# A change to a kernel

A Trainium2 kernel in Tile. Each change is traced through the code before it is run; then its result is given, and at the end why.

## The inputs

From the reference program:

~~~python
D_MODEL = 2048
BATCH = 1
SEQ = 256
DEPTH = 1
MIX_WIDTH = D_MODEL
ATTN_HEAD_DIM = 128
ATTN_WIDTH = MIX_WIDTH // 2
ATTN_HEADS = ATTN_WIDTH // ATTN_HEAD_DIM
MOBA_BLOCK = 256
MOBA_TOPK = 3
MOBA_QCHUNK = 32
REL_BUCKETS = 32
REL_MAX_DIST = 128
SSM_WIDTH = MIX_WIDTH - ATTN_WIDTH
SSM_HEAD_DIM = 64
SSM_HEADS = SSM_WIDTH // SSM_HEAD_DIM
SSM_GROUPS = 2
SSM_HEADS_PER_GROUP = SSM_HEADS // SSM_GROUPS
SSM_STATE = 128
SSM_CONV = 4
SSM_CHUNK = 128
SSM_CONV_CH = SSM_WIDTH + 2 * SSM_GROUPS * SSM_STATE
IN_COLS = 3 * ATTN_WIDTH + SSM_WIDTH + SSM_CONV_CH + SSM_HEADS
FFN_HIDDEN = 256 * (-(-8 * D_MODEL // (3 * 256)))
FFN_CONV = 3
NORM_EPS = 1e-6
NEG = -1e30
kernel_name = 'hybrid_moba_ssd_convffn'
_drawn_inputs = setup_inputs
def setup_inputs(seed: int = 0) -> dict:
    key = jax.random.key(seed)
    ks = jax.random.split(key, 18)
    f32 = jnp.float32
    def normal(k, shape, scale):
        return jax.random.normal(k, shape, f32) * scale
    def gain(k, width):
        return 1.0 + normal(k, (DEPTH, width), 0.02)
    x = normal(ks[0], (BATCH, SEQ, D_MODEL), 1.0)
    rel_bias = normal(ks[1], (REL_BUCKETS, ATTN_HEADS), 0.5)
    ln_mix_pre = gain(ks[2], D_MODEL)
    w_in = normal(ks[3], (DEPTH, D_MODEL, IN_COLS), D_MODEL ** -0.5)
    ssm_conv_w = normal(ks[4], (DEPTH, SSM_CONV, SSM_CONV_CH), SSM_CONV ** -0.5)
    ssm_conv_b = normal(ks[5], (DEPTH, SSM_CONV_CH), 0.02)
    dt0 = jnp.exp(jax.random.uniform(ks[6], (DEPTH, SSM_HEADS), f32, math.log(1e-3), math.log(1e-1)))
    dt_bias = dt0 + jnp.log(-jnp.expm1(-dt0))
    a_log = jnp.log(jax.random.uniform(ks[7], (DEPTH, SSM_HEADS), f32, 1.0, 16.0))
    d_skip = 1.0 + normal(ks[8], (DEPTH, SSM_HEADS), 0.1)
    ssm_norm_w = gain(ks[9], SSM_WIDTH)
    w_out = normal(ks[10], (DEPTH, MIX_WIDTH, D_MODEL), MIX_WIDTH ** -0.5)
    ln_mix_post = gain(ks[11], D_MODEL)
    ln_ffn_pre = gain(ks[12], D_MODEL)
    w_ffn_up = normal(ks[13], (DEPTH, D_MODEL, 2 * FFN_HIDDEN), D_MODEL ** -0.5)
    ffn_conv_w = normal(ks[14], (DEPTH, FFN_CONV, 2 * FFN_HIDDEN), FFN_CONV ** -0.5)
    ffn_conv_b = normal(ks[15], (DEPTH, 2 * FFN_HIDDEN), 0.02)
    w_ffn_down = normal(ks[16], (DEPTH, FFN_HIDDEN, D_MODEL), FFN_HIDDEN ** -0.5)
    ln_ffn_post = gain(ks[17], D_MODEL)
    return {'x': x, 'rel_bias': rel_bias, 'ln_mix_pre': ln_mix_pre, 'w_in': w_in,
            'ssm_conv_w': ssm_conv_w, 'ssm_conv_b': ssm_conv_b, 'dt_bias': dt_bias, 'a_log': a_log,
            'd_skip': d_skip, 'ssm_norm_w': ssm_norm_w, 'w_out': w_out, 'ln_mix_post': ln_mix_post,
            'ln_ffn_pre': ln_ffn_pre, 'w_ffn_up': w_ffn_up, 'ffn_conv_w': ffn_conv_w,
            'ffn_conv_b': ffn_conv_b, 'w_ffn_down': w_ffn_down, 'ln_ffn_post': ln_ffn_post}
def setup_inputs(seed=0):
    import zlib
    import numpy as np
    out = dict(_drawn_inputs(seed))
    spreads = {}
    factors = {'ssm_norm_w': 3.671,
     'ln_mix_post': 3.532,
     'ln_ffn_pre': 3.511,
     'ffn_conv_b': 3.477,
     'ln_ffn_post': 4.892}
    for name, (base, spread) in spreads.items():
        noise = np.random.default_rng([zlib.crc32(name.encode()), seed]).standard_normal(out[name].shape)
        drawn = base * np.exp(spread * noise) if base else spread * noise
        out[name] = jnp.asarray(drawn.astype(out[name].dtype))
    for name, factor in factors.items():
        out[name] = (out[name] * factor).astype(out[name].dtype)
    return out
~~~

## The kernel

This version passes the check below. Parts that the changes do not touch are left out, as marked.

~~~python
from contextlib import ExitStack
import numpy as np
import concourse.bass as bass
import concourse.tile as tile
from concourse import mybir
from concourse._compat import with_exitstack
F32 = mybir.dt.float32
F32R = mybir.dt.float32r
I32 = mybir.dt.int32
BF16 = mybir.dt.bfloat16
AF = mybir.ActivationFunctionType
ALU = mybir.AluOpType
AX = mybir.AxisListType
PSUM = bass.MemoryType.PSUM
DRAM = bass.MemoryType.DRAM
P = 128
D = 2048
S = 256
NT = S // P
KT = D // P
H = 8
SH = 16
SG = 2
FF = 5632
NF = FF // P
HALF = NF // 2
EPS = 1e-6
NEG = -1e30
QSCALE = 128.0 ** -0.5
UE = 1024
RELW = 384
RAWB = 4
SPLB = 4
WARM = 16
C3 = 88 + 24
PIECES = [(0, 256, 0), (1664, 2048, 1), (256, 640, 0), (640, 1152, 0), (1152, 1664, 0)]
V_MIXPOST, V_FFNPRE, V_FFNPOST, V_HEADS = 0, D, 2 * D, 3 * D
def f32(ap):
    return ap.bitcast(F32)
class Weights:
    def __init__(self, nc, pool, units):
        self.nc, self.pool, self.units = nc, pool, units
        self.fetched, self.ready, self.place = 0, [], {}
    def split(self, raw, hi, lo, i, s):
        nc = self.nc
        nc.sync.dma_start(out=raw[:, s], in_=self.units[i][:, s])
        nc.scalar.copy(hi[:, s], raw[:, s])
        nc.vector.tensor_tensor(lo[:, s], raw[:, s], f32(hi[:, s]), op=ALU.subtract)
    def tiles(self, i):
        raw = self.pool.tile([P, UE], F32, name="raw", tag="raw", bufs=RAWB)
        if i in self.place:
            hi, lo = self.place[i]
        else:
            hi, lo = (self.pool.tile([P, UE], F32R, name="w" + n, tag="w" + n, bufs=SPLB)
                      for n in ("hi", "lo"))
        self.ready.append((hi, lo))
        return raw, hi, lo, i
    def begin(self, n):
        self.fetched = n
        return [self.tiles(i) for i in range(n)]
    def fetch(self):
        while self.fetched < len(self.units):
            i = self.fetched
            self.fetched += 1
            self.split(*self.tiles(i), slice(0, UE))
            if i not in self.place:
                return
    def take(self):
        while not self.ready:
            self.fetch()
        return self.ready.pop(0)
@with_exitstack
def decoder_layer(ctx, tc, x, xT, win, wdt, wout, wup, wdown, relb, vec, cols, mconv, fconv,
                  consts, onehot, out):
    nc = tc.nc
    ctx.enter_context(nc.allow_non_contiguous_dma(reason="overlapping rows of the bias table"))
    pers = ctx.enter_context(tc.tile_pool(name="pers", bufs=1))
    wp = ctx.enter_context(tc.tile_pool(name="wp", bufs=1))
    acc = ctx.enter_context(tc.tile_pool(name="acc", bufs=4, space=PSUM))
    msc = ctx.enter_context(tc.tile_pool(name="msc", bufs=4, space=PSUM))
    aux = nc.gpsimd.dma_start
    def row_bcast(off, n):
        return bass.AP(tensor=vec.tensor, offset=vec.offset + off, ap=[[0, P], [1, n]])
    def psum(name):
        return msc.tile([P, 512], F32, name=name, tag="m")
    def tok(t):
        return slice(t * P, (t + 1) * P)
    def chunk(c):
        return slice(c * 512, (c + 1) * 512)
    def rsqrt(a, meanwhile=None):
        w = a.shape[-1]
        y, q, r = (pers.tile([P, w], F32, name="rs" + n, tag=f"rs{n}{w}", bufs=4) for n in "yqr")
        nc.gpsimd.tensor_tensor(y, a, mhalf[:, :w], op=ALU.pow)
        if meanwhile:
            meanwhile()
        if w == 1:
            nc.vector.scalar_tensor_tensor(q, y, a, y, op0=ALU.mult, op1=ALU.mult)
        else:
            nc.vector.tensor_tensor(q, y, y, op=ALU.mult)
            nc.vector.tensor_tensor(q, q, a, op=ALU.mult)
        nc.vector.tensor_scalar(q, q, -0.5, 1.5, op0=ALU.mult, op1=ALU.add)
        nc.vector.tensor_tensor(r, y, q, op=ALU.mult)
        return r
    def mean_rsqrt(src, inv):
        w = src.shape[-1]
        a = pers.tile([P, w], F32, name="rsa", tag=f"rsa{w}", bufs=4)
        nc.vector.tensor_scalar(a, src, inv, EPS, op0=ALU.mult, op1=ALU.add)
        return rsqrt(a)
    def early_sum(parts):
        a, b = (pers.tile([P, 1], F32, name="es" + n, tag="es" + n, bufs=2) for n in "ab")
        nc.vector.tensor_reduce(a, parts, axis=AX.X, op=ALU.add)
        nc.vector.tensor_scalar(b, a, 1.0 / D, EPS, op0=ALU.mult, op1=ALU.add)
        return b
    def late_rsqrt(part, early, meanwhile):
        a = pers.tile([P, 1], F32, name="rsa", tag="rsa1", bufs=4)
        nc.vector.tensor_scalar(a, part, 1.0 / D, early, op0=ALU.mult, op1=ALU.add)
        return rsqrt(a, meanwhile)
    def along_tokens(dst, rs):
        ps = psum("prb")
        for t in range(NT):
            nc.tensor.transpose(ps[:, tok(t)], rs[t].to_broadcast([P, P]), ident)
        nc.scalar.copy(dst, ps[:, :S])
    junk = pers.tile([P, 512], F32, name="junk")
    def square_sum(dst, src):
        nc.scalar.activation(junk, src, AF.Square, accum_out=dst)
    def split_evac(dst, k, ts, ps):
        hi, lo = dst[:, k, 0, ts], dst[:, k, 1, ts]
        nc.scalar.copy(hi, ps)
        nc.vector.tensor_tensor(lo, ps, f32(hi), op=ALU.subtract)
    def split_scaled(dst, k, ts, src, w):
        hi, lo = dst[:, k, 0, ts], dst[:, k, 1, ts]
        nc.scalar.activation(hi, src, AF.Copy, scale=w)
        nc.vector.scalar_tensor_tensor(lo, src, w, f32(hi), op0=ALU.mult, op1=ALU.subtract)
    def cols_part(ps, w, aT, k, j):
        s = tok(j)
        nc.tensor.matmul(ps, w[0][:, s], aT[:, k, :, :], start=(k == 0), stop=False)
        end[0] = nc.tensor.matmul(ps[:, :S], w[1][:, s], aT[:, k, 0, :], start=False,
                                  stop=(k == KT - 1)).ins
    def cols_tok(ps, w, aT, k, j, t):
        s = tok(j)
        both = ps.rearrange("p (b c) -> p b c", b=2)[:, :, tok(t)]
        nc.tensor.matmul(both, w[0][:, s], aT[:, k, :, tok(t)], start=(t == 0 and k == 0),
                         stop=False)
        if t == NT - 1:
            nc.tensor.matmul(ps[:, :S], w[1][:, s], aT[:, k, 0, :], start=False,
                             stop=(k == KT - 1))
    def cols_sum(dst, ps):
        nc.scalar.copy(dst, ps[:, S:])
        nc.vector.tensor_tensor(dst, ps[:, :S], dst, op=ALU.add)
    pending, end = [], [None]
    def defer(units, fn, *args):
        pending.append([units, fn, args])
    def tick():
        ws.fetch()
        for p in pending:
            p[0] -= 1
        due = [p for p in pending if p[0] <= 0]
        pending[:] = [p for p in pending if p[0] > 0]
        for _, fn, args in due:
            with tc.issue_after(end[0]):
                fn(*args)
    def cols_tile(ps, aT):
        for u in range(2):
            w = ws.take()
            for j in range(8):
                cols_part(ps, w, aT, u * 8 + j, j)
            tick()
    def cols_first(pss, aT, after):
        for k in range(KT):
            w = ws.take()
            for i, ps in enumerate(pss):
                cols_part(ps, w, aT, k, i)
            tick()
            after(k)
    def cols_pair(pss, aT):
        w = [[ws.take() for _ in pss] for _ in range(2)]
        for t in range(NT):
            for u in range(2):
                for j in range(8):
                    for i, ps in enumerate(pss):
                        cols_tok(ps, w[u][i], aT, u * 8 + j, j, t)
                if t == NT - 1:
                    for _ in pss:
                        tick()
    def col_psum():
        return acc.tile([P, 512], F32, name="pa", tag="a")
    def chunk_psums():
        return [acc.tile([P, 512], F32, name="pa", tag="a") for _ in range(NT)]
    def rows_part(ps, w, aT, k0, t, first, last):
        for j in range(2):
            s = chunk(j)
            a, b = aT[:, k0 + j, 0, tok(t)], aT[:, k0 + j, 1, tok(t)]
            nc.tensor.matmul(ps, a, w[0][:, s], start=(first and j == 0), stop=False)
            nc.tensor.matmul(ps, a, w[1][:, s], start=False, stop=False)
            end[0] = nc.tensor.matmul(ps, b, w[0][:, s], start=False,
                                      stop=(last and j == 1)).ins
    def rows_chunk(pss, aT, kts, first=True, last=True, done=None):
        n = len(kts)
        for i in range(n):
            w = ws.take()
            for t in range(NT):
                rows_part(pss[t], w, aT, kts[i], t, first and i == 0, last and i == n - 1)
            tick()
        if done:
            for t in range(NT):
                done(t, pss[t])
    def rows_staggered(pss, aT, kts, done, late, first=True):
        n = len(kts) - 8
        for i in range(n):
            w = ws.take()
            for t in range(NT):
                rows_part(pss[t], w, aT, kts[i], t, first and i == 0, False)
            tick()
        tail = [ws.take() for _ in range(8)]
        for t, order in ((0, range(8)), (1, (4, 5, 6, 7, 0, 1, 2, 3))):
            for o, j in enumerate(order):
                rows_part(pss[t], tail[j], aT, kts[n + j], t, first and n == 0 and o == 0, o == 7)
                if t == 1:
                    if j >= 4:
                        tick()
                    if o in late:
                        late[o]()
            done(t, pss[t])
    ws = Weights(nc, wp, [win[i] for i in range(win.shape[0])]
                 + [wout[i] for i in range(wout.shape[0])]
                 + [w for half in range(2)
                    for w in [wup[half * 88 + i] for i in range(88)]
                    + [wdown[half * 44 + i] for i in range(44)]])
    cstt = pers.tile([P, 2 * P + SH], F32, name="cst")
    ident, tri = (cstt[:, i * P:(i + 1) * P] for i in range(2))
    fold = cstt[:2 * SH, 2 * P:]
    ones = tri[:, P - 1:P]
    cw = pers.tile([P, 40], F32, name="cw")
    lnm, lnf, nw = cw[:, :KT], cw[:, KT:2 * KT], cw[:, 2 * KT:]
    mhalf = pers.tile([P, 2], F32, name="mhalf")
    nc.vector.memset(mhalf, -0.5)
    warm = pers.tile([P, 2], F32, name="warm")
    nc.scalar.activation(warm, mhalf, AF.Exp)
    rbc = pers.tile([P, S], F32, name="rbc", tag="rbc", bufs=1)
    zero = pers.tile([P, S], BF16, name="zero")
    nc.vector.memset(zero, 0.0)
    idle = psum("idle")
    for _ in range(WARM):
        nc.tensor.matmul(idle[:, :S], zero[:, :P], zero, start=True, stop=True)
    hT = pers.tile([P, KT, 2, S], F32R, name="hT", tag="h", bufs=1)
    with ExitStack() as mctx:
        mx = mctx.enter_context(tc.tile_pool(name="mx", bufs=1))
        mT = mx.tile([P, KT, 2, S], F32R, name="mT")
        with ExitStack() as actx:
            ax = actx.enter_context(tc.tile_pool(name="ax", bufs=1))
            dr = actx.enter_context(tc.tile_pool(name="dr", bufs=1, space=DRAM))
            xr = pers.tile([P, KT, S], F32, name="xr", tag="mm", bufs=1)
            nc.scalar.dma_start(out=cw, in_=cols)
            def load_x(g, n):
                nc.sync.dma_start(out=xr[:, g:g + n, :], in_=xT[:, g:g + n, :])
                for k in range(g, g + n):
                    split_scaled(hT, k, slice(0, S), xr[:, k, :], lnm[:, k:k + 1])
            wdr = ax.tile([P, KT, SH], F32, name="wdr")
            wd = ax.tile([P, KT, 2 * SH], F32R, name="wd")
            hv = ax.tile([P, 3, SH], F32, name="hv")
            mch = ax.tile([P, 12, 5], F32, name="mch")
            rb = ax.tile([33, H], F32, name="rb")
            oh = ax.tile([33, RELW], F32, name="oh", tag="rel", bufs=1)
            xsq = pers.tile([P, NT, D], F32, name="xsq", tag="xt", bufs=1)
            ssx = ax.tile([P, NT], F32, name="ssx")
            def load_small():
                nc.sync.dma_start(out=wdr, in_=wdt)
                nc.scalar.copy(wd[:, :, :SH], wdr)
                nc.vector.tensor_tensor(wd[:, :, SH:], wdr, f32(wd[:, :, :SH]), op=ALU.subtract)
                for dst, src in ((hv, row_bcast(V_HEADS, 48)), (mch, mconv), (cstt, consts),
                                 (rb, relb), (oh, onehot)):
                    nc.sync.dma_start(out=dst, in_=src)
                nc.vector.tensor_scalar(mch, mch, 0.5, None, op0=ALU.mult)
                nc.scalar.activation(aneg, hv[:, 1, :], AF.Exp)
                nc.vector.tensor_scalar(aneg, aneg, -1.0, None, op0=ALU.mult)
            def load_rows(t):
                nc.sync.dma_start(out=xsq[:, t, :], in_=x[0, tok(t), :])
                nc.scalar.activation(xsq[:, t, :], xsq[:, t, :], AF.Square,
                                     accum_out=ssx[:, t:t + 1])
            rr = ax.tile([P, NT], F32, name="rr")
            rh = ax.tile([P, NT], F32, name="rh")
            aneg = ax.tile([P, SH], F32, name="aneg")
            def token_rms():
                nc.vector.tensor_copy(rr, mean_rsqrt(ssx, 1.0 / D))
                nc.vector.tensor_scalar(rh, rr, 0.5, None, op0=ALU.mult)
# ... lines 286 to 295 left out
            def after(k):
                if k % 2 == 0 and k < 10:
                    load_x(6 + k, 2)
                elif k == 5:
                    load_small()
                elif k in (7, 9):
                    load_rows((k - 7) // 2)
                elif k == 13:
                    token_rms()
# ... lines 305 to 311 left out
            dsb = ax.tile([2 * SH, S], F32, name="dsb")
            nc.scalar.copy(dsb, pd)
            def small(name):
                return ax.tile([P, NT, SH], F32, name=name)
            dts, adt, acs, nacs = (small(n) for n in ("dts", "adt", "acs", "nacs"))
            dec, eacs = (ax.tile([P, SH], F32, name=n) for n in ("dec", "eacs"))
            rows = pers.tile([P, NT, SG, 8, P], F32, name="rows", tag="mm", bufs=1)
            acsT = ax.tile([2 * SH, NT, P], F32R, name="acsT")
            foldr = ax.tile([2 * SH, SH], F32R, name="foldr")
# ... lines 321 to 342 left out
            def decays():
                pc = psum("pc").rearrange("p (i c) -> p i c", c=SH)
                for t in range(NT):
                    nc.tensor.matmul(pc[:, t, :], tri, adt[:, t, :], start=True, stop=True)
                nc.tensor.matmul(pc[:, 2, :], ones.to_broadcast([P, P]), adt[:, 0, :], start=True,
                                 stop=True)
                nc.vector.tensor_copy(acs, pc[:, :NT, :])
                nc.vector.tensor_scalar(nacs, acs, -1.0, None, op0=ALU.mult)
                nc.vector.tensor_tensor(dec, pc[:, 2, :], acs[:, 0, :], op=ALU.subtract)
                nc.scalar.activation(dec, dec, AF.Exp)
                nc.scalar.activation(eacs, acs[:, 1, :], AF.Exp)
            def decay_rows():
                both = ax.tile([P, NT, 2, SH], F32R, name="both")
                hi, lo = both[:, :, 0, :], both[:, :, 1, :]
                nc.vector.tensor_copy(hi, acs)
                nc.vector.tensor_tensor(lo, acs, f32(hi), op=ALU.subtract)
                nc.vector.tensor_copy(foldr, fold)
                pat = psum("pat")
                for t in range(NT):
                    nc.tensor.transpose(pat[:2 * SH, tok(t)],
                                        f32(both[:, t, :, :].rearrange("p i h -> p (i h)")), ident)
                nc.vector.tensor_copy(acsT.rearrange("p t c -> p (t c)"), pat[:2 * SH, :S])
            def conv_mix(f, u, dst):
                wv = mch[:, f, :]
                c, th = (ax.tile([P, S], F32, name="cm" + n, tag="cv", bufs=5) for n in "ct")
                nc.vector.tensor_tensor(u, u, rbc, op=ALU.mult)
                nc.scalar.activation(c, u, AF.Identity, scale=wv[:, 3:4], bias=wv[:, 4:5])
                for sh in (1, 2, 3):
                    nc.vector.scalar_tensor_tensor(c[:, sh:], u[:, :S - sh], wv[:, 3 - sh:4 - sh],
                                                   c[:, sh:], op0=ALU.mult, op1=ALU.add)
                nc.scalar.activation(th, c, AF.Tanh)
                nc.vector.scalar_tensor_tensor(dst, th, 1.0, c, op0=ALU.add, op1=ALU.mult)
            bc = ax.tile([P, 4, S], F32, name="bc")
            xs = [ax.tile([P, 1024], F32, name=f"xs{t}") for t in range(NT)]
            btok = ax.tile([P, SG, P], F32, name="btok")
            cbT = ax.tile([P, NT, SG, P], F32, name="cbT")
            def b_and_c():
                pbt = psum("pbt").rearrange("p (g c) -> p g c", c=P)
                for g in range(SG):
                    nc.tensor.transpose(pbt[:, g, :], bc[:, g, :P], ident)
                nc.scalar.copy(btok, pbt[:, :SG, :])
                pcb = psum("pcb").rearrange("p (t g c) -> p t g c", t=NT, g=SG)
                for t in range(NT):
                    for g in range(SG):
                        nc.tensor.matmul(pcb[:, t, g, :], bc[:, g, tok(t)],
                                         bc[:, 2 + g, tok(t)], start=True, stop=True)
                mask = tri[:, None, None, :].to_broadcast([P, NT, SG, P])
                nc.vector.tensor_tensor(cbT, pcb, mask, op=ALU.mult)
            def x_tokens(f, xsT):
                px = psum("px")
                for t in range(NT):
                    nc.tensor.transpose(px[:, tok(t)], xsT[:, tok(t)], ident)
                for t in range(NT):
                    nc.scalar.copy(xs[t][:, tok(f)], px[:, tok(t)])
            def bias_rows():
                pr = psum("pr")
                nc.tensor.matmul(pr[:H, :RELW], rb, oh, start=True, stop=True)
                rv = ax.tile([H, RELW], F32, name="rv", tag="rel", bufs=1)
                nc.vector.tensor_copy(rv, pr[:H, :RELW])
                rd = dr.tile([H, RELW], F32, name="rd")
                aux(out=rd, in_=rv)
                aux(out=bias, in_=bass.AP(tensor=rd.tensor, offset=rd.offset,
                                          ap=[[1, P], [RELW, H], [1, S]]))
            bv = pers.tile([P, 2, D], F32, name="bv", tag="xt", bufs=1)
            bias = bv[:, 0, :].rearrange("p (h c) -> p h c", h=H)
            v = bv[:, 1, :].rearrange("p (t c) -> p t c", t=NT)
            def per_head(ap):
                return ap[:, :, None].to_broadcast([P, 8, 64])
            def heads(ap):
                return ap.rearrange("p (h d) -> p h d", d=64)
            prev = ax.tile([P, SG, 512], F32, name="prev")
# ... lines 414 to 430 left out
            def ssd_mask(g, i):
                for t in range(NT):
                    seg = rows[:, t, g, i:i + 2, :]
                    nc.vector.tensor_tensor(seg, seg,
                                            cbT[:, t, g, :][:, None, :].to_broadcast([P, 2, P]),
                                            op=ALU.mult)
            def ssd_inputs(t, g):
                hs = slice(g * 8, g * 8 + 8)
                xg = xs[t][:, chunk(g)]
                xc = ax.tile([P, 512], F32, name="xc", tag="xc", bufs=4)
# ... lines 441 to 443 left out
                if t == 0:
                    xd = ax.tile([P, 512], F32, name="xd", tag="xc", bufs=4)
# ... lines 446 to 448 left out
            def ssd_diag(t, g):
                xg = xs[t][:, chunk(g)]
                py = psum("py")
                for i in range(8):
                    nc.tensor.matmul(py[:, i * 64:(i + 1) * 64], rows[:, t, g, i, :],
                                     xcs[t, g][:, i * 64:(i + 1) * 64], start=True, stop=True)
                nc.vector.tensor_tensor(xg, xg, py, op=ALU.add)
                if t == 0:
                    pst = psum("pst")
                    nc.tensor.matmul(pst, btok[:, g, :], xcs[g], start=True, stop=True)
                    nc.scalar.copy(prev[:, g, :], pst)
            def ssd_off(g):
                xg = xs[1][:, chunk(g)]
                po = psum("po")
                nc.tensor.matmul(po, bc[:, 2 + g, tok(1)], prev[:, g, :], start=True, stop=True)
                yo = ax.tile([P, 512], F32, name="yo", tag="xc", bufs=4)
                nc.vector.tensor_tensor(heads(yo), heads(po),
                                        per_head(eacs[:, g * 8:g * 8 + 8]), op=ALU.mult)
                nc.vector.tensor_tensor(xg, xg, yo, op=ALU.add)
            xsTs = [ax.tile([P, S], F32, name="xsT", tag="xsT", bufs=4) for _ in range(4)]
# ... lines 469 to 490 left out
            def v_out(c):
                def fn(t, ps):
                    nc.scalar.activation(v[:, t, chunk(c)], ps, AF.Copy, scale=rr[:, t:t + 1])
                return fn
            for c in range(2):
                rows_chunk(chunk_psums(), hT, range(0, KT, 2), done=v_out(c))
            for f in range(4, 8):
                pa = col_psum()
                cols_tile(pa, hT)
                xsT = ax.tile([P, S], F32, name="xsT", tag="xsT", bufs=4)
# ... lines 501 to 508 left out
            def gate(c):
                def fn(t, ps):
                    sz = ax.tile([P, 512], F32, name="sz", tag="sz", bufs=2)
                    nc.scalar.activation(sz, ps, AF.Tanh, scale=rh[:, t:t + 1])
                    nc.vector.scalar_tensor_tensor(sz, sz, 1.0, ps, op0=ALU.add, op1=ALU.mult)
                    gate_norm(c, t, sz)
                return fn
            def gate_norm(c, t, sz):
                y = xs[t][:, chunk(c)]
                nc.vector.scalar_tensor_tensor(y, sz, rh[:, t:t + 1], y, op0=ALU.mult,
                                               op1=ALU.mult)
                sg = ax.tile([P, 1], F32, name="sg", tag="sg", bufs=2)
                square_sum(sg, y)
                rg = mean_rsqrt(sg, 1.0 / 512)
                nc.vector.tensor_scalar(y, y, rg, None, op0=ALU.mult)
                defer(3, gate_out, c, t)
            def gate_out(c, t):
                y = xs[t][:, chunk(c)]
                pt = psum("pyt").rearrange("p (j c) -> p j c", c=P)
                for j in range(4):
                    nc.tensor.transpose(pt[:, j, :], y[:, tok(j)], ident)
                for j in range(4):
                    k = c * 4 + j
                    split_scaled(mT, 8 + k, tok(t), pt[:, j, :], nw[:, k:k + 1])
            def logits(h, qT, kT):
# ... lines 534 to 536 left out
                pm = ax.tile([P, 3 * P], F32, name="pm", tag="pm", bufs=3)
# ... lines 538 to 540 left out
                st = ax.tile([P, 4], F32, name="st", tag="st", bufs=2)
# ... lines 542 to 552 left out
            def transposed(h, pm):
                pt = psum("ppt")
                for j, i in enumerate((0, 2, 1)):
                    nc.tensor.transpose(pt[:, tok(j)], pm[:, tok(i)], ident)
                pT = ax.tile([P, 3 * P], F32, name="pT", tag="pm", bufs=3)
                nc.scalar.copy(pT, pt[:, :3 * P])
                defer(1, values, h, pT)
            def values(h, pT):
                po = psum("pav")
                nc.tensor.matmul(po[:, :S], v[:, 0, tok(h)], pT[:, :S], start=True, stop=False)
                nc.tensor.matmul(po[:, :P], v[:, 1, tok(h)], pT[:, S:], start=False, stop=True)
                split_evac(mT, h, slice(0, S), po[:, S - 1::-1])
            def head(h):
                pq = col_psum()
                cols_tile(pq, hT)
                qT, kT = (ax.tile([P, S], F32, name=n, tag="qk", bufs=4) for n in ("qT", "kT"))
                cols_sum(kT, pq)
                nc.vector.scalar_tensor_tensor(qT, kT[:, ::-1], QSCALE, rbc[:, ::-1],
                                               op0=ALU.mult, op1=ALU.mult)
                pk = col_psum()
                cols_tile(pk, hT)
                cols_sum(kT, pk)
                nc.vector.tensor_tensor(kT, kT, rbc, op=ALU.mult)
                defer(2, logits, h, qT, kT)
            for h in range(2):
                head(h)
            for c in range(2):
                rows_chunk(chunk_psums(), hT, range(0, KT, 2), done=gate(c))
            for h in range(2, H):
                head(h)
            lo, hi = range(8, KT, 2), range(0, 8, 2)
            first = [chunk_psums() for _ in range(2)]
            for c in range(2):
                rows_chunk(first[c], mT, lo, last=False)
            assert not pending
        mm = pers.tile([P, NT, D], F32, name="mm", tag="mm", bufs=1)
        xt = pers.tile([P, NT, D], F32, name="xt", tag="xt", bufs=1)
        for t in range(NT):
            aux(out=xt[:, t, :], in_=x[0, tok(t), :])
        px = mctx.enter_context(tc.tile_pool(name="px", bufs=1))
        wpost = px.tile([P, D], F32, name="wpost")
        aux(out=wpost, in_=row_bcast(V_MIXPOST, D))
        lnrow = px.tile([P, D], F32, name="lnrow")
        aux(out=lnrow, in_=row_bcast(V_FFNPRE, D))
        own = [px.tile([P, 4, UE], F32R, name=f"own{c}") for c in "hl"]
        ws.place.update({C3 + i: (own[0][:, i, :], own[1][:, i, :]) for i in range(4)})
        ss = [[pers.tile([P, 4], F32, name=f"ss{n}{t}") for t in range(NT)] for n in range(3)]
        ss1 = pers.tile([P, NT, 4], F32, name="ss1")
        h2 = pers.tile([P, KT, 2, S], F32R, name="h2", tag="h", bufs=1)
        def post(c):
            def fn(t, ps):
                square_sum(ss[0][t][:, c:c + 1], ps)
                nc.vector.tensor_tensor(mm[:, t, chunk(c)], ps, wpost[:, chunk(c)], op=ALU.mult)
            return fn
        def last_post(t, ps):
            square_sum(ss[0][t][:, 3:4], ps)
            last = mm[:, t, chunk(3)]
            r = late_rsqrt(ss[0][t][:, 3:4], early[t], lambda: nc.vector.tensor_tensor(
                last, ps, wpost[:, chunk(3)], op=ALU.mult))
            if t == 1:
                for q in range(3):
                    hl = px.tile([P, 512], F32, name="hl", tag="hl", bufs=4)
                    nc.vector.scalar_tensor_tensor(hl, mwl[q], r, xl[q], op0=ALU.mult, op1=ALU.add)
                    features(t, q, hl)
            for q in ((0, 1, 2, 3), (3, 0, 1, 2))[t]:
                x1 = xt[:, t, chunk(q)]
                nc.vector.scalar_tensor_tensor(x1, mm[:, t, chunk(q)], r, x1, op0=ALU.mult,
                                               op1=ALU.add)
                if t == 0 or q == 3:
                    hl = px.tile([P, 512], F32, name="hl", tag="hl", bufs=4)
                    eng = nc.vector if t == 1 else nc.gpsimd
                    eng.tensor_tensor(hl, x1, lnrow[:, chunk(q)], op=ALU.mult)
                    hls.append(hl)
                    if t == 1:
                        features(t, q, hl)
            if t == 0:
                for q in range(3):
                    nc.gpsimd.tensor_tensor(xl[q], xt[:, 1, chunk(q)], xl[q], op=ALU.mult)
            else:
                second_rms()
        def weighted(q):
            nc.gpsimd.tensor_tensor(mwl[q], mm[:, 1, chunk(q)], lnrow[:, chunk(q)], op=ALU.mult)
        mwl = [wpost[:, chunk(q)] for q in range(3)]
        xl = [lnrow[:, chunk(q)] for q in range(3)]
        def features(t, q, hl):
            pt = psum("pxt").rearrange("p (j c) -> p j c", c=P)
            for j in range(4):
                nc.tensor.transpose(pt[:, j, :], hl[:, tok(j)], ident)
            split_evac(h2, slice(q * 4, q * 4 + 4), tok(t), pt)
        def second_rms():
            for t in range(NT):
                for q in range(4):
                    square_sum(ss1[:, t, q:q + 1], xt[:, t, chunk(q)])
            a = pers.tile([P, NT], F32, name="sum1")
            nc.vector.tensor_reduce(a, ss1, axis=AX.X, op=ALU.add)
            sums.append(mean_rsqrt(a, 1.0 / D))
        hls, sums = [], []
        for c in range(2):
            rows_chunk(first[c], mT, hi, first=False, done=post(c))
            weighted(c)
        both = list(lo) + list(hi)
        rows_chunk(chunk_psums(), mT, both, done=post(2))
        weighted(2)
        early = [early_sum(ss[0][t][:, :3]) for t in range(NT)]
        rows_staggered(chunk_psums(), mT, both, last_post,
                       {5: lambda: features(0, 0, hls[0]),
                        6: lambda: [features(0, q, hls[q]) for q in (1, 2)],
                        7: lambda: features(0, 3, hls[3])})
    fp = ctx.enter_context(tc.tile_pool(name="fp", bufs=1))
    fcv = fp.tile([P, 2 * NF, 4], F32, name="fcv")
    aux(out=fcv, in_=fconv)
    wpo = fp.tile([P, D], F32, name="wpo")
    aux(out=wpo, in_=row_bcast(V_FFNPOST, D))
    gT = fp.tile([P, HALF, 2, S], F32R, name="gT")
    fa = pers.tile([P, NT, D], F32, name="fa", tag="mm", bufs=1)
    rb2 = pers.tile([P, S], F32, name="rb2", tag="rbc", bufs=1)
    def conv_ffn(f, ps):
        wv = fcv[:, f, :]
        u, c = (fp.tile([P, S], F32, name="cf" + n, tag="cf", bufs=8) for n in "uc")
        cols_sum(u, ps)
        nc.vector.tensor_tensor(u, u, rb2, op=ALU.mult)
        nc.scalar.activation(c, u, AF.Identity, scale=wv[:, 2:3], bias=wv[:, 3:4])
        for sh in (1, 2):
            nc.vector.scalar_tensor_tensor(c[:, sh:], u[:, :S - sh], wv[:, 2 - sh:3 - sh],
                                           c[:, sh:], op0=ALU.mult, op1=ALU.add)
        return c
    fearly = []
    def fdone(half, c):
        def fn(t, ps):
            f = fa[:, t, chunk(c)]
            if half == 0:
                nc.scalar.copy(f, ps)
                return
            m = ps
            if c < 2:
                nc.vector.tensor_tensor(f, ps, f, op=ALU.add)
                m = f
            square_sum(ss[2][t][:, c:c + 1], m)
            def scale():
                nc.vector.tensor_tensor(f, m, wpo[:, chunk(c)], op=ALU.mult)
            if c < 3:
                scale()
                return
            r = late_rsqrt(ss[2][t][:, 3:4], fearly[t], scale)
            for i, (q, e, eng) in enumerate(PIECES):
                o, x1 = fa[:, t, q:e], xt[:, t, q:e]
                if eng:
                    nc.scalar.activation(o, o, AF.Copy, scale=r)
                    nc.gpsimd.tensor_tensor(x1, x1, o, op=ALU.add)
                else:
                    nc.vector.scalar_tensor_tensor(x1, o, r, x1, op0=ALU.mult, op1=ALU.add)
                (nc.sync if i % 2 else nc.scalar).dma_start(out=out[0, tok(t), q:e], in_=x1)
        return fn
    def gated(i, pg, pu):
        cg = conv_ffn(i, pg)
        nc.scalar.activation(cg, cg, AF.Gelu_apprx_tanh)
        cu = conv_ffn(NF + i, pu)
        k = i % HALF
        nc.vector.tensor_tensor(cu, cg, cu, op=ALU.mult)
        split_evac(gT, k, slice(0, S), cu)
    held = []
    for half in range(2):
        for i in range(half * HALF, (half + 1) * HALF):
            pg, pu = col_psum(), col_psum()
            if i == 0:
                cols_pair([pg, pu], h2)
                defer(2, lambda: along_tokens(rb2, [sums[0][:, t:t + 1] for t in range(NT)]))
                defer(2, gated, i, pg, pu)
            else:
                cols_tile(pg, h2)
                cols_tile(pu, h2)
                gated(i, pg, pu)
        if half == 1:
            own = pers.tile([P, 4, 2, UE], F32R, name="own", tag="h", bufs=1)
            n = len(ws.units) - 8
            ws.place.update({n + i: (own[:, i, 0, :], own[:, i, 1, :]) for i in range(4)})
        for c in range(4):
            if half == 0 and c >= 2:
                held.append([psum("ph") for _ in range(NT)])
                rows_chunk(held[-1], gT, range(0, HALF, 2), last=False)
            elif half == 1 and c == 2:
                rows_chunk(held[0], gT, range(0, HALF, 2), first=False, done=fdone(1, c))
            elif half == 1 and c == 3:
                fearly += [early_sum(ss[2][t][:, :3]) for t in range(NT)]
                rows_staggered(held[1], gT, range(0, HALF, 2), fdone(1, 3), {}, first=False)
            else:
                rows_chunk(chunk_psums(), gT, range(0, HALF, 2), done=fdone(half, c))
def _cols_units(w):
    k, n = w.shape
    a = w.reshape(k // 1024, 8, P, n // P, P)
    return np.ascontiguousarray(a.transpose(3, 0, 2, 1, 4)).reshape(-1, P, UE)
def _rows_units(w):
    k, n = w.shape
    a = w.reshape(k // 256, 2, P, n // 512, 512)
    return np.ascontiguousarray(a.transpose(3, 0, 2, 1, 4)).reshape(n // 512, k // 256, P, UE)
def _one_hot():
    n = np.arange(256)
    nf = np.maximum(n, 1).astype(np.float32)
    large = 16 + (np.log(nf / np.float32(16)) / np.float32(np.log(8.0)) * np.float32(16)).astype(np.int32)
    bucket = np.where(n < 16, n, np.minimum(large, 31))
    oh = np.zeros((33, RELW), np.float32)
    for m in range(RELW):
        d = 255 - m
        oh[bucket[d] if d >= 0 else 32, m] = 1.0
    return oh
def _constants():
    i = np.arange(P)
    c = np.zeros((P, 2 * P + SH), np.float32)
    c[i, i] = 1.0
    c[:, P:2 * P] = i[:, None] <= i[None, :]
    j = np.arange(2 * SH)
    c[j, 2 * P + j % SH] = 1.0
    return c
def kernel(**inputs):
    import concourse.bacc as bacc
    from concourse.bass_utils import run_bass_kernel_spmd
    a = {n: np.asarray(v) for n, v in inputs.items()}
    w_in, w_out, w_up, w_down = (a[n][0] for n in ("w_in", "w_out", "w_ffn_up", "w_ffn_down"))
    def cols(w):
        return _cols_units(w)
    def rows(w):
        return _rows_units(w).reshape(-1, P, UE)
    q, k = (cols(w_in[:, o:o + 1024]).reshape(H, 2, P, UE) for o in (0, 1024))
    first = np.concatenate([w_in[:, 5120:5632], w_in[:, 4096:4608]], axis=1)
    qk = np.stack([q, k], axis=1).reshape(H, -1, P, UE)
    win = np.concatenate([first.reshape(KT, P, UE), rows(w_in[:, 2048:3072]),
                          cols(w_in[:, 4608:5120]), qk[:2].reshape(-1, P, UE),
                          rows(w_in[:, 3072:4096]), qk[2:].reshape(-1, P, UE)])
    wdt = np.ascontiguousarray(w_in[:, 5632:].reshape(KT, P, SH).transpose(1, 0, 2))
    o = _rows_units(w_out)
    ssm, att = [4, 5, 6, 7], [0, 1, 2, 3]
    wout = np.concatenate([o[0, ssm], o[1, ssm], o[0, att], o[1, att],
                           o[2, ssm + att], o[3, ssm + att]])
    up = cols(w_up).reshape(2, NF, 2, P, UE)
    wup = np.ascontiguousarray(up.transpose(1, 0, 2, 3, 4)).reshape(-1, P, UE)
    wup[:4] = wup[[0, 2, 1, 3]]
    d = _rows_units(w_down).reshape(4, 2, HALF // 2, P, UE)
    wdown = np.ascontiguousarray(d.transpose(1, 0, 2, 3, 4)).reshape(-1, P, UE)
    def taps(w, b):
        t = np.concatenate([w[0], b], axis=0)
        return np.ascontiguousarray(t.reshape(t.shape[0], -1, P).transpose(2, 1, 0))
    f4 = np.float32
    arrays = {
        "x": a["x"],
        "xT": np.ascontiguousarray(a["x"][0].reshape(S, KT, P).transpose(2, 1, 0)),
        "win": win,
        "wdt": wdt,
        "wout": wout,
        "wup": wup,
        "wdown": wdown,
        "relb": np.concatenate([a["rel_bias"], np.full((1, H), NEG, f4)]),
# ... lines 804 to 811 left out
    }
    nc = bacc.Bacc("TRN2", target_bir_lowering=False, num_devices=1)
    args, feed = [], {}
    for name, arr in arrays.items():
        arr = np.ascontiguousarray(arr)
        feed[f"in_{name}_dram"] = arr
        args.append(nc.dram_tensor(f"in_{name}_dram", arr.shape, mybir.dt.from_np(arr.dtype),
                                   kind="ExternalInput").ap())
    args.append(nc.dram_tensor("out_0_dram", (1, S, D), F32, kind="ExternalOutput").ap())
    with tile.TileContext(nc) as tc:
        decoder_layer(tc, *args)
    r = run_bass_kernel_spmd(nc, [feed], core_ids=[0])
    return r.results[0]["out_0_dram"]
~~~

## The check

Each version is built for the chip and then run in the instruction-level simulator with its race detector on. The run must end, and the outputs must be finite and agree with the reference within bounds. A version can fail by a data race, a semaphore race, a deadlock, NaN or inf, wrong values, a read of memory that it has not written, or a refusal by the build. The simulator fills memory that was never written with NaN and refuses most reads of bytes that still belong to an earlier tile. Tile gives a tile its slot at its first write; tiles of one tag take their slots in the order in which the code first writes them, while other ready work may be reordered; a deadlock over slots is found when the kernel is built.

## Change 1, to the kernel above

~~~diff
--- before.py
+++ after.py
@@ -1,4 +1,4 @@
-from contextlib import ExitStack
+from contextlib import ExitStack, nullcontext
 import numpy as np
 import concourse.bass as bass
 import concourse.tile as tile
@@ -31,8 +31,9 @@
 RELW = 384
 RAWB = 4
 SPLB = 4
+HOLD = 7
+MORE = {"raw": 2, "whi": 3, "wlo": 3}
 WARM = 16
-C3 = 88 + 24
 PIECES = [(0, 256, 0), (1664, 2048, 1), (256, 640, 0), (640, 1152, 0), (1152, 1664, 0)]
 V_MIXPOST, V_FFNPRE, V_FFNPOST, V_HEADS = 0, D, 2 * D, 3 * D
 def f32(ap):
@@ -40,31 +41,37 @@
 class Weights:
     def __init__(self, nc, pool, units):
         self.nc, self.pool, self.units = nc, pool, units
-        self.fetched, self.ready, self.place = 0, [], {}
+        self.fetched, self.ready, self.more, self.base, self.behind = 0, [], None, 0, 0
+    def deepen(self, pool):
+        self.more, self.base, self.behind = pool, self.fetched, MORE["whi"]
     def split(self, raw, hi, lo, i, s):
         nc = self.nc
         nc.sync.dma_start(out=raw[:, s], in_=self.units[i][:, s])
         nc.scalar.copy(hi[:, s], raw[:, s])
         nc.vector.tensor_tensor(lo[:, s], raw[:, s], f32(hi[:, s]), op=ALU.subtract)
+    def place(self, i, n, bufs, dtype):
+        pool = self.pool
+        if self.more and (i - self.base) % (bufs + MORE[n]) < MORE[n]:
+            pool, bufs = self.more, MORE[n]
+        return pool.tile([P, UE], dtype, name=n, tag=n, bufs=bufs)
     def tiles(self, i):
-        raw = self.pool.tile([P, UE], F32, name="raw", tag="raw", bufs=RAWB)
-        if i in self.place:
-            hi, lo = self.place[i]
-        else:
-            hi, lo = (self.pool.tile([P, UE], F32R, name="w" + n, tag="w" + n, bufs=SPLB)
-                      for n in ("hi", "lo"))
+        raw = self.place(i, "raw", RAWB, F32)
+        hi, lo = (self.place(i, n, SPLB, F32R) for n in ("whi", "wlo"))
         self.ready.append((hi, lo))
         return raw, hi, lo, i
     def begin(self, n):
         self.fetched = n
         return [self.tiles(i) for i in range(n)]
     def fetch(self):
-        while self.fetched < len(self.units):
+        if self.fetched < len(self.units):
             i = self.fetched
             self.fetched += 1
             self.split(*self.tiles(i), slice(0, UE))
-            if i not in self.place:
-                return
+    def tick(self):
+        self.fetch()
+        if self.behind:
+            self.behind -= 1
+            self.fetch()
     def take(self):
         while not self.ready:
             self.fetch()
@@ -139,11 +146,12 @@
     def cols_tok(ps, w, aT, k, j, t):
         s = tok(j)
         both = ps.rearrange("p (b c) -> p b c", b=2)[:, :, tok(t)]
-        nc.tensor.matmul(both, w[0][:, s], aT[:, k, :, tok(t)], start=(t == 0 and k == 0),
-                         stop=False)
+        end[0] = nc.tensor.matmul(both, w[0][:, s], aT[:, k, :, tok(t)],
+                                  start=(t == 0 and k == 0), stop=False).ins
         if t == NT - 1:
-            nc.tensor.matmul(ps[:, :S], w[1][:, s], aT[:, k, 0, :], start=False,
-                             stop=(k == KT - 1))
+            end[0] = nc.tensor.matmul(ps[:, :S], w[1][:, s], aT[:, k, 0, :], start=False,
+                                      stop=(k == KT - 1)).ins
+        return end[0]
     def cols_sum(dst, ps):
         nc.scalar.copy(dst, ps[:, S:])
         nc.vector.tensor_tensor(dst, ps[:, :S], dst, op=ALU.add)
@@ -151,7 +159,7 @@
     def defer(units, fn, *args):
         pending.append([units, fn, args])
     def tick():
-        ws.fetch()
+        ws.tick()
         for p in pending:
             p[0] -= 1
         due = [p for p in pending if p[0] <= 0]
@@ -172,16 +180,20 @@
                 cols_part(ps, w, aT, k, i)
             tick()
             after(k)
-    def cols_pair(pss, aT):
-        w = [[ws.take() for _ in pss] for _ in range(2)]
-        for t in range(NT):
-            for u in range(2):
-                for j in range(8):
-                    for i, ps in enumerate(pss):
-                        cols_tok(ps, w[u][i], aT, u * 8 + j, j, t)
-                if t == NT - 1:
-                    for _ in pss:
-                        tick()
+    def cols_held(pss, aT):
+        w = []
+        def first():
+            w.extend(ws.take() for _ in range(2 * len(pss)))
+            for k in range(KT):
+                for i, ps in enumerate(pss):
+                    yield cols_tok(ps, w[k // 8 * len(pss) + i], aT, k, k % 8, 0)
+        def second(q):
+            for i, ps in enumerate(pss):
+                for k in range(q * 4, q * 4 + 4):
+                    cols_tok(ps, w[k // 8 * len(pss) + i], aT, k, k % 8, 1)
+                if q % 2:
+                    tick()
+        return first, second
     def col_psum():
         return acc.tile([P, 512], F32, name="pa", tag="a")
     def chunk_psums():
@@ -205,21 +217,20 @@
             for t in range(NT):
                 done(t, pss[t])
     def rows_staggered(pss, aT, kts, done, late, first=True):
-        n = len(kts) - 8
+        n = len(kts) - HOLD
         for i in range(n):
             w = ws.take()
             for t in range(NT):
                 rows_part(pss[t], w, aT, kts[i], t, first and i == 0, False)
             tick()
-        tail = [ws.take() for _ in range(8)]
-        for t, order in ((0, range(8)), (1, (4, 5, 6, 7, 0, 1, 2, 3))):
-            for o, j in enumerate(order):
-                rows_part(pss[t], tail[j], aT, kts[n + j], t, first and n == 0 and o == 0, o == 7)
+        tail = [ws.take() for _ in range(HOLD)]
+        for t in range(NT):
+            for j in range(HOLD):
+                rows_part(pss[t], tail[j], aT, kts[n + j], t, first and n + j == 0, j == HOLD - 1)
                 if t == 1:
-                    if j >= 4:
-                        tick()
-                    if o in late:
-                        late[o]()
+                    tick()
+                    if j in late:
+                        late[j]()
             done(t, pss[t])
     ws = Weights(nc, wp, [win[i] for i in range(win.shape[0])]
                  + [wout[i] for i in range(wout.shape[0])]
@@ -589,13 +600,12 @@
         xt = pers.tile([P, NT, D], F32, name="xt", tag="xt", bufs=1)
         for t in range(NT):
             aux(out=xt[:, t, :], in_=x[0, tok(t), :])
+        ws.deepen(ctx.enter_context(tc.tile_pool(name="wq", bufs=1, side="right")))
         px = mctx.enter_context(tc.tile_pool(name="px", bufs=1))
         wpost = px.tile([P, D], F32, name="wpost")
         aux(out=wpost, in_=row_bcast(V_MIXPOST, D))
         lnrow = px.tile([P, D], F32, name="lnrow")
         aux(out=lnrow, in_=row_bcast(V_FFNPRE, D))
-        own = [px.tile([P, 4, UE], F32R, name=f"own{c}") for c in "hl"]
-        ws.place.update({C3 + i: (own[0][:, i, :], own[1][:, i, :]) for i in range(4)})
         ss = [[pers.tile([P, 4], F32, name=f"ss{n}{t}") for t in range(NT)] for n in range(3)]
         ss1 = pers.tile([P, NT, 4], F32, name="ss1")
         h2 = pers.tile([P, KT, 2, S], F32R, name="h2", tag="h", bufs=1)
@@ -609,60 +619,62 @@
             last = mm[:, t, chunk(3)]
             r = late_rsqrt(ss[0][t][:, 3:4], early[t], lambda: nc.vector.tensor_tensor(
                 last, ps, wpost[:, chunk(3)], op=ALU.mult))
-            if t == 1:
-                for q in range(3):
-                    hl = px.tile([P, 512], F32, name="hl", tag="hl", bufs=4)
-                    nc.vector.scalar_tensor_tensor(hl, mwl[q], r, xl[q], op0=ALU.mult, op1=ALU.add)
-                    features(t, q, hl)
-            for q in ((0, 1, 2, 3), (3, 0, 1, 2))[t]:
+            for q in range(4):
                 x1 = xt[:, t, chunk(q)]
                 nc.vector.scalar_tensor_tensor(x1, mm[:, t, chunk(q)], r, x1, op0=ALU.mult,
                                                op1=ALU.add)
-                if t == 0 or q == 3:
-                    hl = px.tile([P, 512], F32, name="hl", tag="hl", bufs=4)
-                    eng = nc.vector if t == 1 else nc.gpsimd
-                    eng.tensor_tensor(hl, x1, lnrow[:, chunk(q)], op=ALU.mult)
-                    hls.append(hl)
-                    if t == 1:
-                        features(t, q, hl)
-            if t == 0:
-                for q in range(3):
-                    nc.gpsimd.tensor_tensor(xl[q], xt[:, 1, chunk(q)], xl[q], op=ALU.mult)
-            else:
-                second_rms()
-        def weighted(q):
-            nc.gpsimd.tensor_tensor(mwl[q], mm[:, 1, chunk(q)], lnrow[:, chunk(q)], op=ALU.mult)
-        mwl = [wpost[:, chunk(q)] for q in range(3)]
-        xl = [lnrow[:, chunk(q)] for q in range(3)]
-        def features(t, q, hl):
+                nc.vector.tensor_tensor(hls[t][q], x1, lnrow[:, chunk(q)], op=ALU.mult)
+        def hl_tiles():
+            return [px.tile([P, 512], F32, name="hl", tag="hl", bufs=4) for _ in range(4)]
+        def features(t, q, since=None):
             pt = psum("pxt").rearrange("p (j c) -> p j c", c=P)
-            for j in range(4):
-                nc.tensor.transpose(pt[:, j, :], hl[:, tok(j)], ident)
-            split_evac(h2, slice(q * 4, q * 4 + 4), tok(t), pt)
+            with ahead(since):
+                for j in range(4):
+                    nc.tensor.transpose(pt[:, j, :], hls[t][q][:, tok(j)], ident)
+                split_evac(h2, slice(q * 4, q * 4 + 4), tok(t), pt)
+        def ahead(since):
+            if since is None:
+                return nullcontext()
+            return tc.high_priority(offset=tc.cur_priority - since)
         def second_rms():
             for t in range(NT):
                 for q in range(4):
                     square_sum(ss1[:, t, q:q + 1], xt[:, t, chunk(q)])
             a = pers.tile([P, NT], F32, name="sum1")
             nc.vector.tensor_reduce(a, ss1, axis=AX.X, op=ALU.add)
-            sums.append(mean_rsqrt(a, 1.0 / D))
-        hls, sums = [], []
+            return mean_rsqrt(a, 1.0 / D)
+        hls = [hl_tiles()]
         for c in range(2):
             rows_chunk(first[c], mT, hi, first=False, done=post(c))
-            weighted(c)
         both = list(lo) + list(hi)
         rows_chunk(chunk_psums(), mT, both, done=post(2))
-        weighted(2)
         early = [early_sum(ss[0][t][:, :3]) for t in range(NT)]
-        rows_staggered(chunk_psums(), mT, both, last_post,
-                       {5: lambda: features(0, 0, hls[0]),
-                        6: lambda: [features(0, q, hls[q]) for q in (1, 2)],
-                        7: lambda: features(0, 3, hls[3])})
+        since = []
+        def done(t, ps):
+            if t == 0:
+                last_post(t, ps)
+                since.append(tc.cur_priority)
+        begun = [col_psum() for _ in range(2)]
+        pss = chunk_psums()
+        rows_staggered(pss, mT, both, done, {HOLD - 4 + q: lambda q=q: features(0, q) for q in range(4)})
+        begun += [psum("pq") for _ in range(2)]
+        held_first, held_second = cols_held(begun, h2)
+        marks = list(held_first())
+        hls.append(hl_tiles())
+        with ahead(since[0]):
+            last_post(1, pss[1])
+        for q, mark in ((0, marks[48]), (1, marks[63])):
+            with tc.issue_after(mark):
+                features(1, q, since[0])
+        for q in range(4):
+            held_second(q)
+            if q < 2:
+                with tc.issue_after(end[0]):
+                    features(1, q + 2, since[0])
+        sums = second_rms()
     fp = ctx.enter_context(tc.tile_pool(name="fp", bufs=1))
     fcv = fp.tile([P, 2 * NF, 4], F32, name="fcv")
     aux(out=fcv, in_=fconv)
-    wpo = fp.tile([P, D], F32, name="wpo")
-    aux(out=wpo, in_=row_bcast(V_FFNPOST, D))
     gT = fp.tile([P, HALF, 2, S], F32R, name="gT")
     fa = pers.tile([P, NT, D], F32, name="fa", tag="mm", bufs=1)
     rb2 = pers.tile([P, S], F32, name="rb2", tag="rbc", bufs=1)
@@ -712,20 +724,18 @@
         split_evac(gT, k, slice(0, S), cu)
     held = []
     for half in range(2):
-        for i in range(half * HALF, (half + 1) * HALF):
+        if half == 0:
+            along_tokens(rb2, [sums[:, t:t + 1] for t in range(NT)])
+            for i in range(2):
+                defer(1 + 2 * i, gated, i, *begun[2 * i:2 * i + 2])
+        for i in range(max(2, half * HALF), (half + 1) * HALF):
             pg, pu = col_psum(), col_psum()
-            if i == 0:
-                cols_pair([pg, pu], h2)
-                defer(2, lambda: along_tokens(rb2, [sums[0][:, t:t + 1] for t in range(NT)]))
-                defer(2, gated, i, pg, pu)
-            else:
-                cols_tile(pg, h2)
-                cols_tile(pu, h2)
-                gated(i, pg, pu)
+            cols_tile(pg, h2)
+            cols_tile(pu, h2)
+            gated(i, pg, pu)
         if half == 1:
-            own = pers.tile([P, 4, 2, UE], F32R, name="own", tag="h", bufs=1)
-            n = len(ws.units) - 8
-            ws.place.update({n + i: (own[:, i, 0, :], own[:, i, 1, :]) for i in range(4)})
+            wpo = pers.tile([P, D], F32, name="wpo", tag="h", bufs=1)
+            aux(out=wpo, in_=row_bcast(V_FFNPOST, D))
         for c in range(4):
             if half == 0 and c >= 2:
                 held.append([psum("ph") for _ in range(NT)])
@@ -785,7 +795,7 @@
                            o[2, ssm + att], o[3, ssm + att]])
     up = cols(w_up).reshape(2, NF, 2, P, UE)
     wup = np.ascontiguousarray(up.transpose(1, 0, 2, 3, 4)).reshape(-1, P, UE)
-    wup[:4] = wup[[0, 2, 1, 3]]
+    wup[:8] = wup[[0, 2, 4, 6, 1, 3, 5, 7]]
     d = _rows_units(w_down).reshape(4, 2, HALF // 2, P, UE)
     wdown = np.ascontiguousarray(d.transpose(1, 0, 2, 3, 4)).reshape(-1, P, UE)
     def taps(w, b):
~~~

### Trace

1. The diff, hunk by hunk.
 - `HOLD = 7`, `MORE`: three extra slots each for tags `whi` and `wlo`, two for `raw`; `C3` goes.
 - `Weights`: `place` becomes a method choosing pool `wp` or the added pool; `deepen` and `tick` are new; the dictionary goes.
 - `cols_tok`: records `end[0]` and returns it.
 - `tick`: calls `ws.tick`.
 - `cols_pair` becomes `cols_held`: a generator `first` (tokens 0) and `second(q)` (tokens 1).
 - `rows_staggered`: a tail of 7 units, both token tiles in the same order.
 - `ws.deepen(...)` opens pool `wq`; both `own` tiles go.
 - `last_post`, `features`, `second_rms`: `hl` tiles come in two sets of four; the GpSimd multiplies go.
 - The calling sequence: four `begun` PSUM tiles, `marks`, `issue_after`.
 - FFN loop: `gated` for i = 0, 1 is deferred; `wpo` takes tag "h".
 - `wup[:8]` is reordered.

2. Unit order. Do the units taken by `cols_held` hold the right columns? Before the permutation the `wup` order is (f, gate/up, k half): 0 and 1 are gate 0, 2 and 3 up 0, 4 and 5 gate 1, 6 and 7 up 1. After `[0, 2, 4, 6, 1, 3, 5, 7]` the first four are k half 0 of gate 0, up 0, gate 1, up 1, and the next four are k half 1. `w[k // 8 * len(pss) + i]` with `len(pss)` = 4 matches. `wout` has 32 units: 4+4 for `lo`, 4+4 for `hi`, 8 for chunk 2, 8 for chunk 3 (n = 1, then 7). So the next take is the first `wup` unit, and the values line up.

3. The `rows_staggered` tail. `tail` takes 7 units, and `t` = 1 releases them in order j = 0..6 with a `tick` each. `start` is `first and n + j == 0`; with n = 1 the group was started in the loop for each `t`, and in the last FFN call `first=False`. For 11 `kts`, n = 4. Seven units fit seven slots, so this part does not stall on slots.

4. PSUM tags. Tag "a" has 4 bufs: `begun` takes 2 and `pss` takes 2. Tag "m" has 4: `pq` takes 2, leaving 2 for `pxt`. The `pq` tiles are first written in `first()`, after the t = 0 features. Their readers, `gated` for i = 1, are deferred by 3 units; the tiles in between, `pxt` and the `prb` of `along_tokens`, cycle through the other slots or wait for released ones. The first chunk-2 tiles `pa` wait on `last_post`. No loop is visible through these.

5. SBUF space. `wq` is (2+3+3) × 4 KiB = 32 KiB. In the mixer tail `own` (2 × 16 KiB) goes, so that sum stays level. In the FFN `wq` adds 32 KiB and `wpo` leaves 8 KiB: 32 + about 54 = 86 KiB, against 88 KiB for `mT`, `px` and `wq` earlier. The peak does not grow by this count.

6. `hl` slots. `hls[0]` holds four tiles written by `last_post(0)` and read by `features(0, q)` at j = 3..6. `hls[1]` is first written by `last_post(1)`, and its slots free after those transposes, all of which come earlier. The name `hls[1]` exists before `last_post(1)` indexes it. `early`, `since` and `sums` are likewise bound before use.

7. How many weight slots exist after `deepen`? `place` uses `(i - self.base) % (bufs + MORE[n]) < MORE[n]`: for `whi`, residues 0, 1, 2 of 7 go to `wq` (3 slots) and residues 3..6 to `wp` (4 slots). Units u and u+7 share a residue and a pool. At most 7 units can hold a `whi` tile.

8. How many units does `cols_held` hold? `w.extend(ws.take() for _ in range(2 * len(pss)))` with `begun` = 2 `col_psum` + 2 `psum("pq")` gives 8 takes. Call them U0..U7. `first` reads the hi of U(k//8·4+i) for every k and i on tokens 0. `second` reads the same hi again, and the lo, on tokens 1. So U0 is read at i = 0, k = 0..7 in `first`, and again by `second(0)` (k = 0..3) and `second(1)` (k = 4..7). U7 is read in `first` at i = 3, k = 8..15. By step 7, U7's `nc.scalar.copy(hi[:, s], raw[:, s])` waits for U0's release.

9. Could reordering free U0 before U7 is needed? U0 serves only `pss[0]`, so its accumulation chain does not itself read U7. `second(0)` on i = 0 needs h2 k = 0..3 for tokens 1, from `features(1, 0)`, queued after `marks[48]`. `marks` has 16 × 4 = 64 entries; index 48 is k = 12, i = 0, which reads U4. That much can run without U7.

10. `second(1)` on i = 0 reads `aT[:, k, :, tok(t)]` for k = 4..7, tokens 1. Only `split_evac` in `features(1, 1)` writes those bytes. Its transposes stand under `tc.issue_after(marks[63])`, and entry 63 is k = 15, i = 3: a matmul whose stationary operand is U7's hi. The cycle is: U7's hi copy → release of U0 → `second(1)` matmuls, i = 0 → h2 k = 4..7, tokens 1 → transposes of `features(1, 1)` → `marks[63]` → U7's hi. Every edge is a data, slot or stated queue-order edge.

11. Does anything supply an eighth slot? The removed `own` tiles did so before: 4 placed slots plus 4 of `SPLB` made 8. Now `MORE["whi"]` = 3 gives 7. The `behind` counter adds fetches, not slots. `tc.high_priority` alters preference, not dependencies. `wlo` has the same count, and U0's lo is read only in `second`, so it closes the same way. The left-out lines of `kernel` feed arrays only and cannot add a slot.

12. Remaining places. `wpo` in tag "h" waits for the last reader of `h2`, which precedes it in half 1; its first reader is `scale` in half 1. `ws.tick` fetches at most twice, in unit order. PE transposes write fp32 into PSUM as before. No earlier fault appears.

13. Weighing. The one fault found is the eighth held unit in seven slots, with the features' ordering edge on a matmul that needs it. It holds on every schedule and would be met when slots are assigned at build time. A deadlock is forecast.

Verdict before the run: it deadlocks (chance of passing: 5 in 100).

### Result

The version deadlocked.

~~~text
DeadlockException: Deadlock detected!
Tile wpo_9407 (needed by I-9408, InstDMACopy from kernel.py::738) is waiting for a slot of tag 'h' of pool 'pers' (bufs=1); all of that tag's slots are held by h2_3082.
Tile whi_3613 (needed by I-3616, InstTensorCopy from kernel.py::50) is waiting for a slot of tag 'whi' (without tag= or offset=, a tile's tag is its name) of pool 'wp' (bufs=4); all of that tag's slots are held by whi_3505, whi_3560, whi_3579, whi_3598.
Tile whi_3767 (needed by I-3770, InstTensorCopy from kernel.py::50) is waiting for a slot of tag 'whi' (without tag= or offset=, a tile's tag is its name) of pool 'wq' (bufs=3); all of that tag's slots are held by whi_3517, whi_3529, whi_3541.
Tile raw_3961 (needed by I-3964, InstDMACopy from kernel.py::49) is waiting for a slot of tag 'raw' (without tag= or offset=, a tile's tag is its name) of pool 'wq' (bufs=2); all of that tag's slots are held by raw_3794, raw_3808.
Tile raw_3875 (needed by I-3878, InstDMACopy from kernel.py::49) is waiting for a slot of tag 'raw' (without tag= or offset=, a tile's tag is its name) of pool 'wp' (bufs=4); all of that tag's slots are held by raw_3612, raw_3766, raw_3780, raw_3861.
If the tiles on a line above must be live at the same time, raise bufs= for their tag or give some of them another tag.
  line 831, in kernel: with tile.TileContext(nc) as tc:
~~~

## Trying a fix

Steps 7 to 10 found it: `whi_3613` is U7 and waits for U0, `whi_3505`; the other six holders are U1 to U6, and `whi_3767` is next. `marks[63]` is the cycle's only edge that needs U7; `marks[62]` reads U6, already resident, without another slot.

~~~diff
--- before.py
+++ after.py
@@ -664,5 +664,5 @@
         with ahead(since[0]):
             last_post(1, pss[1])
-        for q, mark in ((0, marks[48]), (1, marks[63])):
+        for q, mark in ((0, marks[48]), (1, marks[62])):
             with tc.issue_after(mark):
                 features(1, q, since[0])
~~~

`marks[62]` is k = 15, i = 2, so `features(1, 1)` and then `second(1)` for i = 0 can finish without U7; U0 is released and U7 loads. `features(1, 2)` still follows an i = 3 matmul behind U7, but U0's release does not need it. No tile or byte is added. The risk is a later slot fault that this deadlock hid, since nothing past it has been run. Chance of passing: 77 in 100.

The patched version passed the check.

The run confirms that the build now orders everything and that values and races pass in the simulator; the patched version was not run on a chip. The patch cures the cycle, since the transposes of `features(1, 1)` no longer follow a matmul on a unit without a slot. It gives up more than one matmul of ordering: U7 loads only after U0 is released, so the eight matmuls of `first` that read U7 (i = 3, k = 8 to 15) now come after `features(1, 1)`. A fourth `MORE["whi"]` slot is another place, but its 4 KiB per partition would have to be taken from something else, such as a `raw` slot.

## Why change 1 failed

A tile takes a free slot of its tag at its first write, so an instruction named by `tc.issue_after` must not read, or wait for a reader of, a tile whose slot is freed only by what that edge holds back. The rule comes from the check's statement on slots and from the code's queue-order edge.

Before the change `cols_pair` took four units, which `SPLB` could hold at once, and no h2 write was ordered behind a matmul on a later unit.

On a chip. The build stops while the instructions are being ordered, so no program exists and nothing reaches a chip.

The trace in hindsight. Steps 7, 8 and 10 decided it, with the right cycle. The patched version shows that seven slots suffice for eight taken units once the edge stands on an earlier matmul, so the count is a fault only together with that edge, as step 13 has it.

Step 11 is false where it says of `wlo` that "it closes the same way"; its count and the place of its reads are right. `marks[63]` needs no lo: `cols_tok` reads `w[1]` only at `t == NT - 1`, so the eighth lo can wait for `second(1)` to free the first one.

Step 8 is loose where it has `second` read the lo "on tokens 1": that matmul takes `aT[:, k, 0, :]`, which covers both token tiles. Step 4's "chunk-2 tiles `pa`" do not wait on `last_post` if chunk 2 of the mixer is meant, since their slots come from tiles that `post` reads; the tiles that wait on it are the `col_psum` tiles of i = 2. Neither slip bears on the verdict. The patched version adds no tile, and its pass closes the doubts over PSUM and space.

To carry over. When a change raises how many weight units are held at once, count each tag's slots (hi and lo separately, both pools) against the units that must be live before the instruction named in an `issue_after` edge, and ask which tiles that instruction, and what it waits for, really read.
